# A change to a kernel

A Trainium2 kernel in Tile for eight cores. Each change is traced through the code before it is run; then its result is given, and at the end why.

## The inputs

From the reference program:

~~~python
D_MODEL = 2048
BATCH = 1
SEQ = 1024
DEPTH = 1
MEM_LEN = 256
MIX_WIDTH = D_MODEL
A_WIDTH = MIX_WIDTH // 2
A_HEAD_DIM = 128
A_HEADS = A_WIDTH // A_HEAD_DIM
CONV_K = 5
CHUNK = 64
B_WIDTH = MIX_WIDTH // 4
B_HEAD_DIM = 64
B_Q_HEADS = B_WIDTH // B_HEAD_DIM
B_KV_HEADS = B_Q_HEADS // 4
WINDOW = 128
C_WIDTH = MIX_WIDTH // 4
C_HEADS = 4
C_HEAD_DIM = C_WIDTH // C_HEADS
ROPE_THETA = 10000.0
EPS = 1e-6
IN_SIZES = (A_WIDTH, A_WIDTH, A_WIDTH, A_WIDTH, A_HEADS, A_HEADS, A_HEADS, A_HEADS,
            B_WIDTH, B_KV_HEADS * B_HEAD_DIM, B_KV_HEADS * B_HEAD_DIM, B_WIDTH,
            C_WIDTH, C_WIDTH)
IN_WIDTH = sum(IN_SIZES)
kernel_name = "hybrid_deltanet_swa_sink_memxattn_layer"
F32 = jnp.float32
_drawn_inputs = setup_float32
def setup_float32(seed: int = 0) -> dict:
    key = jax.random.key(0)
    ks = jax.random.split(key, 20)
    nrm = lambda k_, shape: jax.random.normal(k_, shape, F32)
    x = nrm(ks[0], (BATCH, SEQ, D_MODEL))
    mem = nrm(ks[1], (BATCH, MEM_LEN, D_MODEL))
    norm_w = 1.0 + 0.02 * nrm(ks[2], (DEPTH, D_MODEL))
    w_in = nrm(ks[3], (DEPTH, D_MODEL, IN_WIDTH)) * D_MODEL ** -0.5
    conv_w_a = nrm(ks[4], (DEPTH, CONV_K, 3 * A_WIDTH)) * CONV_K ** -0.5
    a_log_fwd = jnp.log(jax.random.uniform(ks[5], (DEPTH, A_HEADS), F32, 1.0, 16.0))
    a_log_bwd = jnp.log(jax.random.uniform(ks[6], (DEPTH, A_HEADS), F32, 1.0, 16.0))
    dt_f = jnp.exp(jax.random.uniform(ks[7], (DEPTH, A_HEADS), F32, jnp.log(1e-3), jnp.log(1e-1)))
    dt_b = jnp.exp(jax.random.uniform(ks[8], (DEPTH, A_HEADS), F32, jnp.log(1e-3), jnp.log(1e-1)))
    dt_bias_fwd = dt_f + jnp.log(-jnp.expm1(-dt_f))
    dt_bias_bwd = dt_b + jnp.log(-jnp.expm1(-dt_b))
    o_norm_a = 1.0 + 0.02 * nrm(ks[9], (DEPTH, A_HEAD_DIM))
    q_norm_b = 1.0 + 0.02 * nrm(ks[10], (DEPTH, B_HEAD_DIM))
    k_norm_b = 1.0 + 0.02 * nrm(ks[11], (DEPTH, B_HEAD_DIM))
    sink_b = 0.5 * nrm(ks[12], (DEPTH, B_Q_HEADS))
    mem_norm_w = 1.0 + 0.02 * nrm(ks[13], (DEPTH, D_MODEL))
    w_mem_kv = nrm(ks[14], (DEPTH, D_MODEL, 2 * C_WIDTH)) * D_MODEL ** -0.5
    q_norm_c = 1.0 + 0.02 * nrm(ks[15], (DEPTH, C_HEAD_DIM))
    k_norm_c = 1.0 + 0.02 * nrm(ks[16], (DEPTH, C_HEAD_DIM))
    w_out = nrm(ks[17], (DEPTH, MIX_WIDTH, D_MODEL)) * MIX_WIDTH ** -0.5
    return {"x": x, "mem": mem, "norm_w": norm_w, "w_in": w_in, "conv_w_a": conv_w_a,
            "a_log_fwd": a_log_fwd, "a_log_bwd": a_log_bwd, "dt_bias_fwd": dt_bias_fwd,
            "dt_bias_bwd": dt_bias_bwd, "o_norm_a": o_norm_a, "q_norm_b": q_norm_b,
            "k_norm_b": k_norm_b, "sink_b": sink_b, "mem_norm_w": mem_norm_w,
            "w_mem_kv": w_mem_kv, "q_norm_c": q_norm_c, "k_norm_c": k_norm_c, "w_out": w_out}
def setup_float32(seed=0):
    import zlib
    import numpy as np
    out = dict(_drawn_inputs(seed))
    spreads = {}
    factors = {'norm_w': 4.548,
     'o_norm_a': 22.56,
     'q_norm_b': 22.415,
     'k_norm_b': 23.25,
     'sink_b': 8.0,
     'mem_norm_w': 8.0,
     'q_norm_c': 8.0,
     'k_norm_c': 8.0}
    for name, (base, spread) in spreads.items():
        noise = np.random.default_rng([zlib.crc32(name.encode()), seed]).standard_normal(out[name].shape)
        drawn = base * np.exp(spread * noise) if base else spread * noise
        out[name] = __import__('jax').numpy.asarray(drawn.astype(out[name].dtype))
    for name, factor in factors.items():
        out[name] = (out[name] * factor).astype(out[name].dtype)
    return out
def setup_inputs():
    return {k: jnp.asarray(v).astype(jnp.bfloat16) for k, v in setup_float32(0).items()}
~~~

## The kernel

This version passes the check below. Parts that the changes do not touch are left out, as marked.

~~~python
import numpy as np
import ml_dtypes
from concourse import mybir, bass
A = mybir.AluOpType
F = mybir.ActivationFunctionType
DT = mybir.dt
BF, FH, FP = DT.bfloat16, DT.float16, DT.float32
X_AX = mybir.AxisListType.X
EPS = 1e-6
RG = [list(range(8))]
def input_shard_spec():
    return {}
def _consts():
    i = np.arange(128)
    p, m = i[:, None], i[None, :]
    c = {}
    c["ident"] = (p == m)
    c["ones"] = np.ones((128, 128))
    c["triF"] = (p <= m)
    c["triB"] = (p >= m)
    c["noff"] = -(p != m).astype(np.float32)
    c["bones"] = (p // 64 == m // 64)
    rot = np.zeros((128, 128))
    for b in (0, 64):
        for d in range(32):
            rot[b + d + 32, b + d] = -1.0
            rot[b + d, b + d + 32] = 1.0
    c["rot"] = rot
    names = list(c)
    cf = np.concatenate([np.asarray(c[n], np.float32) for n in names], 1).astype(np.float16)
    lv = []
    for k in range(7):
        b = 1 << k
        same = (p // (2 * b) == m // (2 * b))
        lv.append(same & ((p // b) % 2 == 0) & ((m // b) % 2 == 1))
        lv.append(same & ((p // b) % 2 == 1) & ((m // b) % 2 == 0))
    lv = np.concatenate([np.asarray(a, np.float32) for a in lv], 1).astype(np.float16)
    inv = 10000.0 ** (-np.arange(0, 64, 2, dtype=np.float64) / 64)
    ang = np.arange(1024)[None, :] * inv[i % 32][:, None]
    cs = np.stack([np.cos(ang), np.sin(ang)], 0).astype(np.float16)
    j = np.arange(384)[None, :]
    mid = (j >= p) & (j <= p + 256)
    left = mid & (j >= 128)
    right = mid & (j < 256)
    mk = np.stack([np.stack([left, mid, mid]), np.stack([mid, mid, right])])
    mk = np.where(mk, 0.0, -1e30).astype(ml_dtypes.bfloat16)
    g4 = np.tile(np.array([1, 1, -1, -1], np.float32), (128, 8))
    return names, cf, lv, cs, mk, g4
def kernel(tc, ins, outs):
    nc = tc.nc
    V, S, G, T = nc.vector, nc.scalar, nc.gpsimd, nc.tensor
    pid = nc.partition_id()
    half = pid % 2
    jj = pid // 2
    kvh = pid // 4
    ds = bass.ds
    x = ins["x"][0]
    w_in = ins["w_in"][0]
    out = outs[0][0]
    phase = {"cur": [], "gate": None}
    def act(*a, **k):
        r = S.activation(*a, **k)
        if phase["gate"] is not None:
            dep(r, phase["gate"])
        phase["cur"].append(r)
        return r
    def dep(later, earlier):
        tc.add_manual_dep(later.ins, earlier.ins.name,
                          mybir.DependencyInfo(mybir.DependencyClass.NoSync, mybir.DependencyReason.DATA),
                          reason="order")
    def act_set(name):
        r = S.preload_act_table_set(name)
        for e in phase["cur"]:
            dep(r, e)
        phase["cur"] = []
        phase["gate"] = r
    names, cf_np, lv_np, cs_np, mk_np, g4_np = _consts()
    with tc.sbuf_pool(name="sb", bufs=1) as sb, tc.psum_pool(name="ps", bufs=5) as pp:
        cur = {"p": sb, "cm": None}
        def st(shape, dtype, name, **k):
            p = k.pop("pool", None) or cur["p"]
            return p.tile(shape, dtype, name=name, tag=k.pop("tag", name), **k)
        def so(shape, dtype, name, **k):
            return st(shape, dtype, name, pool=sb, **k)
        def region(name):
            if cur["cm"] is not None:
                cur["cm"].__exit__(None, None, None)
                cur["cm"], cur["p"] = None, sb
            if name is not None:
                cur["cm"] = tc.tile_pool(name=name, bufs=1, reuse_waits="tile")
                cur["p"] = cur["cm"].__enter__()
        def fhalf(name, dtype=FH):
            return st([128, 1152], dtype, name, tag="h", bufs=4)
        def ffull(name):
            return st([128, 1152], FP, name, tag="f", bufs=2)
        def psa(name, dtype=FP):
            return pp.tile([128, 512 if dtype == FP else 1024], dtype, name=name, tag="a", bufs=5)
        def psb(name, dtype=FP):
            return pp.tile([128, 512 if dtype == FP else 1024], dtype, name=name, tag="b", bufs=3)
        def load(dst, src):
            nc.sync.dma_start(out=dst, in_=src)
        def col(v):
            return v.rearrange("(p o) -> p o", o=1)
        region("e1")
        nw = so([128, 16], BF, "nw")
        mnw = so([128, 16], BF, "mnw")
        cw = so([128, 15], BF, "cw")
# ... lines 108 to 111 left out
        wA = st([128, 16, 3, 128], BF, "wA")
        cf = so([128, 7, 128], FH, "cf")
        with nc.allow_non_contiguous_dma("small vectors"):
            load(nw[:], ins["norm_w"][0].rearrange("(k p) -> p k", p=128))
            for k in range(16):
                nc.sync.dma_start_transpose(out=xt[k][:], in_=x[:, k * 128:(k + 1) * 128])
                load(wA[:, k, :, :], w_in[k * 128:(k + 1) * 128, 0:3072].rearrange("p (c h j) -> p c h j", c=3, h=8)[:, :, ds(pid, 1), :].rearrange("p c h j -> p c (h j)"))
            load(cf[:].rearrange("p a b -> p (a b)"), nc.inline_tensor(cf_np, name="c_cf")[:, :])
            for c in range(3):
                load(cw[:, c * 5:(c + 1) * 5], ins["conv_w_a"][0, :, ds(pid * 128 + c * 1024, 128)].rearrange("k p -> p k"))
            wg = so([128, 16, 32], BF, "wg")
            load(wg[:], w_in[:, 4096:4128].rearrange("(k p) c -> p k c", p=128))
            def wload(name, off, n):
                t = so([128, 16, n], BF, name, tag="w4" if n == 128 else name, bufs=3 if n == 128 else 1)
                load(t[:], w_in[:, ds(off, n)].rearrange("(k p) c -> p k c", p=128))
                return t
            wvb = wload("wvb", kvh * 64 + 4768, 64)
            for i, n in enumerate(("dt_bias_fwd", "dt_bias_bwd", "a_log_fwd", "a_log_bwd")):
                load(gv[:, i:i + 1], ins[n][0:1, ds(pid, 1)].to_broadcast([128, 1]))
            g4 = so([128, 8, 4], FP, "g4")
            load(g4[:].rearrange("p a b -> p (a b)"), nc.inline_tensor(g4_np, name="c_g4")[:, :])
            memt = so([128, 16, 256], BF, "memt", tag="w8", bufs=2)
            for k in range(16):
                nc.sync.dma_start_transpose(out=memt[:, k, :], in_=ins["mem"][0, :, k * 128:(k + 1) * 128])
            load(mnw[:], ins["mem_norm_w"][0].rearrange("(k p) -> p k", p=128))
            wmk = so([128, 16, 2, 128], BF, "wmk", tag="w8", bufs=2)
            for c in range(2):
                load(wmk[:, :, c, :], ins["w_mem_kv"][0][:, ds(jj * 128 + c * 512, 128)].rearrange("(k p) c -> p k c", p=128))
            wkb = wload("wkb", kvh * 64 + 4640, 64)
            wqb = wload("wqb", jj * 128 + 4128, 128)
            wqc = wload("wqc", jj * 128 + 5408, 128)
            lv = so([128, 14, 128], FH, "lv")
            load(lv[:].rearrange("p a b -> p (a b)"), nc.inline_tensor(lv_np, name="c_lv")[:, :])
            load(vec[:, 0:1], col(ins["o_norm_a"][0]))
            load(vec[:, 1:2], col(ins["q_norm_c"][0]))
            load(vec[:, 2:3], col(ins["k_norm_c"][0]))
            for a in range(2):
# ... lines 149 to 151 left out
        C = {n: cf[:, i, :] for i, n in enumerate(names)}
        HS = [slice(0, 512), slice(512, 1024)]
        eps1 = so([128, 4], FP, "eps1")
# ... lines 155 to 160 left out
        xn = so([128, 16, 1024], BF, "xn")
# ... lines 162 to 179 left out
        rs = so([128, 1024], FP, "rs")
# ... lines 181 to 191 left out
        rsc = so([128, 8], FP, "rsc")
        act(rsc[:], psc[:, 0:8], F.Ln, bias=eps1[:, 0:1], scale=1.0 / 2048)
        act(rsc[:], rsc[:], F.Exp, scale=-0.5)
        cwf = st([128, 15], FP, "cwf")
        V.tensor_copy(cwf[:], cw[:])
        dg = st([128, 15, 128], FH, "dg")
        for i in (5, 6, 7, 8, 9, 0, 1, 2, 3, 4, 10, 11, 12, 13, 14):
            G.tensor_scalar(dg[:, i, :], C["ident"], cwf[:, i:i + 1], None, A.mult)
        wvg = so([128, 16, 68], BF, "wvg")
        V.tensor_copy(wvg[:, :, 64:68].unsqueeze(3), wg[:].rearrange("p k (g h) -> p k g h", g=4)[:, :, :, ds(pid, 1)])
        V.tensor_copy(wvg[:, :, 0:64], wvb[:])
        pad = [st([128, 1028], FH, f"pad{c}", tag="sg", bufs=4) for c in range(3)]
        for c in (1, 0, 2):
            V.memset(pad[c][:, 0:2], 0.0)
            V.memset(pad[c][:, 1026:1028], 0.0)
            for n in range(2):
                V.tensor_tensor(pad[c][:, 2 + n * 512:514 + n * 512], pq[c][n][:], rs[:, HS[n]], A.mult)
        gr = so([128, 8, 4], FP, "gr")
        vbuf = so([128, 10, 64], FH, "vbuf")
        V.memset(vbuf[:, 0, :], 0.0)
        V.memset(vbuf[:, 9, :], 0.0)
        for hh in range(2):
            pvg = psb(f"pvg{hh}")
            for t4 in range(4):
                t = hh * 4 + t4
                for k in range(16):
                    T.matmul(pvg[:, t4 * 68:t4 * 68 + 68], lhsT=xn[:, k, t * 128:(t + 1) * 128], rhs=wvg[:, k, :],
                             start=(k == 0), stop=(k == 15))
            v4 = pvg[:, 0:272].rearrange("p (t c) -> p t c", c=68)
            rb = rsc[:, hh * 4:hh * 4 + 4].unsqueeze(2)
            V.tensor_tensor(gr[:, hh * 4:hh * 4 + 4, :], v4[:, :, 64:68], rb.to_broadcast([128, 4, 4]), A.mult)
            V.tensor_tensor(vbuf[:, 1 + hh * 4:5 + hh * 4, :], v4[:, :, 0:64], rb.to_broadcast([128, 4, 64]), A.mult)
# ... lines 224 to 241 left out
        V.tensor_copy(gh[:], gr[:, :, 0:2])
        V.tensor_tensor(gl[:], gr[:, :, 0:2], gh[:], A.subtract)
        def conv(c):
            s = so([128, 1024], FH, "silu2") if c == 2 else st([128, 1024], FP, f"silu{c}")
            pcs = []
            for n in range(2):
                pc = psa(f"pc{c}{n}")
                for i in range(5):
                    T.matmul(pc[:], lhsT=dg[:, c * 5 + i, :], rhs=pad[c][:, n * 512 + i:n * 512 + i + 512],
                             start=(i == 0), stop=(i == 4))
                pcs.append(pc)
            return s, pcs
        sk_, pck = conv(1)
        D = []
        for d in range(2):
# ... lines 257 to 274 left out
            for hh in range(2):
# ... lines 276 to 285 left out
                G.affine_select(out=et[:], in_=et[:], pattern=[[0, 4], [sgn, 128]], compare_op=A.is_ge, fill=-30000.0,
                                base=0, channel_multiplier=-sgn)
                act(db[:, hh * 4:hh * 4 + 4, :].rearrange("p a b -> p (a b)"), et[:].rearrange("p a b -> p (a b)"), F.Exp)
            D.append(dict(eg=eg, db=db, kdc=kdc, egc=ge[:, 0, :], cd=ge[:, 1, :]))
        sq_, pcq = conv(0)
        act_set("silu_and_others")
        for n in range(2):
            act(sk_[:, HS[n]], pck[n][:], F.Silu)
        sv_, pcv = conv(2)
        for n in range(2):
            act(sq_[:, HS[n]], pcq[n][:], F.Silu)
        for n in range(2):
            act(sv_[:, HS[n]], pcv[n][:], F.Silu)
        act_set("natural_log_exp_and_others")
        nrm = {}
        for c, s in ((1, sk_), (0, sq_)):
            sq = st([128, 1024], BF, f"qsq{c}", tag="qsq", bufs=1)
            t = so([128, 1024], FH, f"nrm{c}")
            for n in range(2):
                S.activation(sq[:, HS[n]], s[:, HS[n]], F.Square)
                pn = psb(f"pn{c}{n}")
                T.matmul(pn[:], lhsT=C["ones"], rhs=sq[:, HS[n]], start=True, stop=True)
                r = st([128, 512], FP, f"rn{c}{n}", tag="rn", bufs=2)
                act(r[:], pn[:], F.Ln, bias=eps1[:, 0:1])
                act(r[:], r[:], F.Exp, scale=-0.5)
                V.tensor_tensor(t[:, HS[n]], s[:, HS[n]], r[:], A.mult)
            nrm[c] = t
        qT, kT, vT = nrm[0], nrm[1], sv_
        identb = C["ident"].unsqueeze(1).to_broadcast([128, 4, 128])
        def r3(ap, c=4):
            return ap.rearrange("p (c i) -> p c i", c=c)
        def chunk_setup():
            kkn = so([128, 8, 128], FH, "kkn", tag="mkT0", bufs=2)
            qkt = so([128, 8, 128], FH, "qkt", tag="mkT0", bufs=2)
# ... lines 320 to 348 left out
            for d in range(2):
# ... lines 350 to 356 left out
                V.tensor_tensor(qd[:], qT[:], dd["eg"][:], A.mult)
                dd.update(ak=ak, ke=ke, qd=qd, vtok=vtok)
        def inverse():
            for k in range(7):
                lev = []
                for d in range(2):
                    dd = D[d]
                    mkT = so([128, 8, 128], FH, f"mkT{d}_{k}", tag=f"mkT{d}", bufs=2)
                    E = V if k < 2 else G
                    E.tensor_tensor(mkT[:], dd["at"][:], lv[:, 2 * k + d, :].unsqueeze(1).to_broadcast([128, 8, 128]), A.mult)
                    Zn = so([128, 8, 128], FH, f"Z{d}_{k}", tag=f"Z{d}", bufs=2)
                    Xn = so([128, 8, 128], FH, f"X{d}_{k}", tag=f"X{d}", bufs=1) if k < 6 else None
                    yi = so([128, 8, 128], FH, f"Y{d}_{k}", tag=f"Y{d}", bufs=2) if k else None
                    lev.append((mkT, Zn, Xn, yi))
                if k == 0:
                    for d in range(2):
                        mkT, Zn, Xn, yi = lev[d]
                        V.tensor_tensor(Zn[:], mkT[:], C["ident"].unsqueeze(1).to_broadcast([128, 8, 128]), A.add)
                        py = psa(f"py{d}_0", FH)
                        for c in range(8):
                            T.transpose(py[:, c * 128:(c + 1) * 128], mkT[:, c, :], C["ident"])
                        V.tensor_tensor(Xn[:], r3(py[:], 8), C["ident"].unsqueeze(1).to_broadcast([128, 8, 128]), A.add)
                    yield 1
                else:
                    for d in range(2):
                        mkT, Zn, Xn, yi = lev[d]
                        for hh in range(2):
                            py = psa(f"py{d}{hh}_{k}")
                            for c4 in range(4):
                                T.matmul(py[:, c4 * 128:(c4 + 1) * 128], lhsT=mkT[:, hh * 4 + c4, :], rhs=D[d]["X"][:, hh * 4 + c4, :], start=True, stop=True)
                            V.tensor_tensor(yi[:, hh * 4:hh * 4 + 4, :], r3(py[:]), identb, A.add)
                    yield 1
                    for d in range(2):
                        mkT, Zn, Xn, yi = lev[d]
                        for hh in range(2):
                            pz = psa(f"pz{d}{hh}_{k}")
                            for c4 in range(4):
                                T.matmul(pz[:, c4 * 128:(c4 + 1) * 128], lhsT=yi[:, hh * 4 + c4, :], rhs=D[d]["Z"][:, hh * 4 + c4, :], start=True, stop=True)
                            S.activation(Zn[:, hh * 4:hh * 4 + 4, :].rearrange("p a b -> p (a b)"), pz[:], F.Copy)
                        if k < 6:
                            for hh in range(2):
                                px = psa(f"px{d}{hh}_{k}")
                                for c4 in range(4):
                                    T.matmul(px[:, c4 * 128:(c4 + 1) * 128], lhsT=D[d]["Z"][:, hh * 4 + c4, :], rhs=yi[:, hh * 4 + c4, :], start=True, stop=True)
                                if d == 0:
                                    S.activation(Xn[:, hh * 4:hh * 4 + 4, :].rearrange("p a b -> p (a b)"), px[:], F.Copy)
                                else:
                                    V.tensor_copy(Xn[:, hh * 4:hh * 4 + 4, :].rearrange("p a b -> p (a b)"), px[:])
                    yield 1
                for d in range(2):
                    D[d]["X"], D[d]["Z"] = lev[d][2], lev[d][1]
        def operators():
            for d in range(2):
                dd = D[d]
                dd["uw"] = [so([128, 4, 2, 128], FH, f"uw{d}{q}", tag=f"Y{d}", bufs=2) for q in range(2)]
                dd["qp"] = so([128, 8, 128], FH, f"qp{d}", tag=f"mkT{d}", bufs=2)
                dd["npm"] = so([128, 8, 128], FH, f"npm{d}", tag=f"mkT{d}", bufs=2)
            order = [(0, 0), (1, 1), (0, 1), (1, 0)]
            for d, hh in order:
                dd = D[d]
                for q in range(2):
                    pu = psa(f"pu{d}{hh}{q}")
                    for c2 in range(2):
                        c = hh * 4 + q * 2 + c2
                        for a, rhs in enumerate((dd["vtok"], dd["ke"])):
                            T.matmul(pu[:, (c2 * 2 + a) * 128:(c2 * 2 + a + 1) * 128], lhsT=dd["Z"][:, c, :], rhs=rhs[:, c, :], start=True, stop=True)
                    dst = dd["uw"][hh][:, q * 2:q * 2 + 2, :, :].rearrange("p a b c -> p (a b c)")
                    if q == 0:
                        S.activation(dst, pu[:], F.Copy)
                    else:
                        V.tensor_copy(dst, pu[:])
            yield 1
            for d, hh in order:
                dd = D[d]
                for q in range(2):
                    pu = psa(f"pw{d}{hh}{q}")
                    c0 = hh * 4 + q * 2
                    for c2 in range(2):
                        T.matmul(pu[:, c2 * 256:(c2 + 1) * 256], lhsT=dd["uw"][hh][:, q * 2 + c2, 1, :], rhs=dd["ak"][:, c0 + c2, :, :].rearrange("p a b -> p (a b)"), start=True, stop=True)
                    p4 = pu[:].rearrange("p (c a b) -> p c a b", c=2, a=2)
                    V.tensor_tensor(dd["qp"][:, c0:c0 + 2, :], dd["qd"][:, c0 * 128:c0 * 128 + 256].rearrange("p (c b) -> p c b", c=2), p4[:, :, 0, :], A.subtract)
                    S.activation(dd["npm"][:, c0:c0 + 2, :], p4[:, :, 1, :], F.Copy, scale=-1.0)
            yield 1
        R = {}
        def xnh(k, off, n):
            return xn[:, k, ds(off, n)]
        def mem_prep():
            mnwf = so([128, 16], FP, "mnwf")
            G.tensor_copy(mnwf[:], mnw[:])
            msq = st([128, 16, 256], BF, "msq")
            G.tensor_tensor(msq[:], memt[:], memt[:], A.mult)
            for k in range(16):
                G.tensor_scalar(memt[:, k, :], memt[:, k, :], mnwf[:, k:k + 1], None, A.mult)
            n = 8
            while n >= 2:
                G.tensor_tensor(msq[:, 0:n, :], msq[:, 0:n, :], msq[:, n:2 * n, :], A.add)
                n //= 2
            msr = so([128, 2, 256], BF, "msr")
            G.tensor_copy(msr[:], msq[:, 0:2, :])
            R["msr"] = msr
            wkd = so([128, 16, 128], BF, "wkd", tag="w4", bufs=3)
            for a in range(2):
                G.tensor_copy(wkd[:, :, a * 64:(a + 1) * 64], wkb[:])
            R["wkd"] = wkd
        def side():
            msr, wkd = R["msr"], R["wkd"]
            csq = st([128, 2, 1152], FH, "csq")
            cst = nc.inline_tensor(cs_np.transpose(1, 0, 2).copy(), name="c_cs")
            load(csq[:, :, 0:512], cst[:, :, ds(half * 512, 512)])
            load(csq[:, :, 512:1152], cst[:, :, ds(half * 384, 640)])
# ... lines 467 to 500 left out
            for k in range(16):
                T.matmul(pc[:], lhsT=wqc[:, k, :], rhs=xnh(k, half * 512, 512), start=(k == 0), stop=(k == 15))
                if k % 8 == 7:
                    yield
            V.tensor_tensor(qc[:, 0:512], pc[:], rs[:, ds(half * 512, 512)], A.mult)
            pm = psb("pm")
            for i in range(2):
                T.matmul(pm[:, 0:256], lhsT=C["ones"], rhs=msr[:, i, :], start=(i == 0), stop=(i == 1))
            for t in range(2):
                for i in range(2):
                    T.matmul(pm[:, 256 + t:257 + t], lhsT=msr[:, i, t * 128:(t + 1) * 128], rhs=C["ones"][:, 0:1], start=(i == 0), stop=(i == 1))
            rsm = so([128, 258], FP, "rsm")
            act(rsm[:], pm[:, 0:258], F.Ln, bias=eps1[:, 0:1], scale=1.0 / 2048)
            act(rsm[:], rsm[:], F.Exp, scale=-0.5)
            rb = ffull("rb")
            for o, n in ((0, 512), (512, 512), (1024, 128)):
                pn = psb(f"pnb{o}")
# ... lines 518 to 521 left out
            pmk = psb("pmk")
            for k in range(16):
                T.matmul(pmk[:, 0:256], lhsT=wmk[:, k, 0, :], rhs=memt[:, k, :], start=(k == 0), stop=(k == 15))
            for t in range(2):
                for k in range(16):
                    T.matmul(pmk[:, 256 + t * 128:384 + t * 128], lhsT=memt[:, k, t * 128:(t + 1) * 128], rhs=wmk[:, k, 1, :], start=(k == 0), stop=(k == 15))
                yield
            V.tensor_tensor(qc[:, 512:768], pmk[:, 0:256], rsm[:, 0:256], A.mult)
            vc = st([128, 2, 128], FH, "vc")
            V.tensor_tensor(vc[:], pmk[:, 256:512].rearrange("p (t b) -> p t b", t=2), rsm[:, 256:258].unsqueeze(2).to_broadcast([128, 2, 128]), A.mult)
            qbn = fhalf("qbn")
            V.scalar_tensor_tensor(qbn[:, 0:512], qb[:, 0:512], vecf[:, 3:4], rb[:, 0:512], A.mult, A.mult)
            V.scalar_tensor_tensor(qbn[:, 512:1152], qb[:, 512:1152], vecf[:, 4:5], rb[:, 512:1152], A.mult, A.mult)
            sqc = fhalf("sqc", BF)
# ... lines 536 to 559 left out
            kwin = st([128, 768], FH, "kwin")
            V.tensor_copy(kwin[:], kbuf[:, ds(half * 128, 768)])
            vwin = st([128, 6, 64], FH, "vwin")
            V.tensor_copy(vwin[:], vbuf[:, ds(half * 4, 6), :])
            yield
            sc_c = 128 ** -0.5
# ... lines 566 to 615 left out
            def b_out(i):
                p = psb(f"pob{i}")
                for h in range(2):
                    for t in range(3):
                        T.matmul(p[h * 64:(h + 1) * 64, 0:128], lhsT=vwin[:, i + t, :],
                                 rhs=pBTs[2 * i + h][:, t * 128:(t + 1) * 128], start=(t == 0), stop=(t == 2))
                S.activation(ob[:, i * 128:(i + 1) * 128], p[:, 0:128], F.Copy)
# ... lines 623 to 630 left out
            def c_out():
                p = psb("poc")
                for m in range(2):
                    T.matmul(p[:].rearrange("p (t b) -> p t b", t=4), lhsT=vc[:, m, :], rhs=pCT[:, :, m, :], start=(m == 0), stop=(m == 1))
                S.activation(oc[:], p[:], F.Copy)
# ... lines 636 to 651 left out
            b_out(3)
            yield
            act_set("silu_and_others")
            zs = so([128, 2, 512], FH, "zs")
            mbc = so([128, 2, 512], FH, "mbc")
            for a, (w, o_) in enumerate(((wzb, ob), (wzc, oc))):
                pz_ = psb(f"pz{a}")
                for k in range(16):
                    T.matmul(pz_[:], lhsT=w[:, k, :], rhs=xnh(k, half * 512, 512), start=(k == 0), stop=(k == 15))
                    if k % 8 == 7:
                        yield
                V.tensor_tensor(zs[:, a, :], pz_[:], rs[:, ds(half * 512, 512)], A.mult)
                act(zs[:, a, :], zs[:, a, :], F.Silu)
                G.tensor_tensor(mbc[:, a, :], o_[:], zs[:, a, :], A.mult)
            R["mbc"] = mbc
            gz = so([128, 1024], FH, "gz")
            for n in range(2):
                pz_ = psb(f"pza{n}")
                for k in range(16):
                    T.matmul(pz_[:], lhsT=wza[:, k, :], rhs=xn[:, k, HS[n]], start=(k == 0), stop=(k == 15))
                    if k % 8 == 7:
                        yield
                V.tensor_tensor(gz[:, HS[n]], pz_[:], rs[:, HS[n]], A.mult)
                act(gz[:, HS[n]], gz[:, HS[n]], F.Silu)
            R["gz"] = gz
            act_set("natural_log_exp_and_others")
            yield
        region("bc")
        for stage in (chunk_setup, inverse, operators):
            for n in stage() or ():
                pass
        mem_prep()
        for _ in side():
            pass
        gz, mbc, wo = R["gz"], R["mbc"], R["wo"]
# ... lines 687 to 768 left out
~~~

## The check

Each version is built for the chip and then run in the instruction-level simulator with its race detector on. The run must end, and the outputs must be finite and agree with the reference within bounds. A version can fail by a data race, a semaphore race, a deadlock, NaN or inf, wrong values, a read of memory that it has not written, or a refusal by the build. The simulator fills memory that was never written with NaN and refuses most reads of bytes that still belong to an earlier tile. Tile gives a tile its slot at its first write; tiles of one tag take their slots in the order in which the code first writes them, while other ready work may be reordered; a deadlock over slots is found when the kernel is built.

## Change 1, to the kernel above

~~~diff
--- before.py
+++ after.py
@@ -75,7 +75,8 @@
         phase["cur"] = []
         phase["gate"] = r
     names, cf_np, lv_np, cs_np, mk_np, g4_np = _consts()
-    with tc.sbuf_pool(name="sb", bufs=1) as sb, tc.psum_pool(name="ps", bufs=5) as pp:
+    with tc.sbuf_pool(name="sb", bufs=1) as sb, tc.psum_pool(name="ps", bufs=5) as pp, \
+            tc.manual_schedule(engines={mybir.EngineType.Pool}):
         cur = {"p": sb, "cm": None}
         def st(shape, dtype, name, **k):
             p = k.pop("pool", None) or cur["p"]
@@ -115,33 +116,33 @@
             load(nw[:], ins["norm_w"][0].rearrange("(k p) -> p k", p=128))
             for k in range(16):
                 nc.sync.dma_start_transpose(out=xt[k][:], in_=x[:, k * 128:(k + 1) * 128])
-                load(wA[:, k, :, :], w_in[k * 128:(k + 1) * 128, 0:3072].rearrange("p (c h j) -> p c h j", c=3, h=8)[:, :, ds(pid, 1), :].rearrange("p c h j -> p c (h j)"))
-            load(cf[:].rearrange("p a b -> p (a b)"), nc.inline_tensor(cf_np, name="c_cf")[:, :])
-            for c in range(3):
-                load(cw[:, c * 5:(c + 1) * 5], ins["conv_w_a"][0, :, ds(pid * 128 + c * 1024, 128)].rearrange("k p -> p k"))
+                G.dma_start(out=wA[:, k, :, :], in_=w_in[k * 128:(k + 1) * 128, 0:3072].rearrange("p (c h j) -> p c h j", c=3, h=8)[:, :, ds(pid, 1), :].rearrange("p c h j -> p c (h j)"))
+                if k == 3:
+                    load(cf[:].rearrange("p a b -> p (a b)"), nc.inline_tensor(cf_np, name="c_cf")[:, :])
+                    for c in range(3):
+                        load(cw[:, c * 5:(c + 1) * 5], ins["conv_w_a"][0, :, ds(pid * 128 + c * 1024, 128)].rearrange("k p -> p k"))
             wg = so([128, 16, 32], BF, "wg")
             load(wg[:], w_in[:, 4096:4128].rearrange("(k p) c -> p k c", p=128))
             def wload(name, off, n):
-                t = so([128, 16, n], BF, name, tag="w4" if n == 128 else name, bufs=3 if n == 128 else 1)
+                t = so([128, 16, n], BF, name, tag="w4" if n == 128 else name, bufs=4 if n == 128 else 1)
                 load(t[:], w_in[:, ds(off, n)].rearrange("(k p) c -> p k c", p=128))
                 return t
-            wvb = wload("wvb", kvh * 64 + 4768, 64)
             for i, n in enumerate(("dt_bias_fwd", "dt_bias_bwd", "a_log_fwd", "a_log_bwd")):
                 load(gv[:, i:i + 1], ins[n][0:1, ds(pid, 1)].to_broadcast([128, 1]))
             g4 = so([128, 8, 4], FP, "g4")
             load(g4[:].rearrange("p a b -> p (a b)"), nc.inline_tensor(g4_np, name="c_g4")[:, :])
-            memt = so([128, 16, 256], BF, "memt", tag="w8", bufs=2)
-            for k in range(16):
-                nc.sync.dma_start_transpose(out=memt[:, k, :], in_=ins["mem"][0, :, k * 128:(k + 1) * 128])
+            lv = so([128, 10, 128], FH, "lv")
+            load(lv[:].rearrange("p a b -> p (a b)"), nc.inline_tensor(lv_np[:, 0:1280].copy(), name="c_lv")[:, :])
+            wkb = wload("wkb", kvh * 64 + 4640, 64)
+            wqb = wload("wqb", jj * 128 + 4128, 128)
+            memn = st([128, 2, 2048], BF, "memn")
+            load(memn[:], ins["mem"][0].rearrange("(t p) d -> p t d", p=128))
             load(mnw[:], ins["mem_norm_w"][0].rearrange("(k p) -> p k", p=128))
+            wqc = wload("wqc", jj * 128 + 5408, 128)
             wmk = so([128, 16, 2, 128], BF, "wmk", tag="w8", bufs=2)
             for c in range(2):
                 load(wmk[:, :, c, :], ins["w_mem_kv"][0][:, ds(jj * 128 + c * 512, 128)].rearrange("(k p) c -> p k c", p=128))
-            wkb = wload("wkb", kvh * 64 + 4640, 64)
-            wqb = wload("wqb", jj * 128 + 4128, 128)
-            wqc = wload("wqc", jj * 128 + 5408, 128)
-            lv = so([128, 14, 128], FH, "lv")
-            load(lv[:].rearrange("p a b -> p (a b)"), nc.inline_tensor(lv_np, name="c_lv")[:, :])
+            wvb = wload("wvb", kvh * 64 + 4768, 64)
             load(vec[:, 0:1], col(ins["o_norm_a"][0]))
             load(vec[:, 1:2], col(ins["q_norm_c"][0]))
             load(vec[:, 2:3], col(ins["k_norm_c"][0]))
@@ -196,10 +197,14 @@
         V.tensor_copy(cwf[:], cw[:])
         dg = st([128, 15, 128], FH, "dg")
         for i in (5, 6, 7, 8, 9, 0, 1, 2, 3, 4, 10, 11, 12, 13, 14):
-            G.tensor_scalar(dg[:, i, :], C["ident"], cwf[:, i:i + 1], None, A.mult)
-        wvg = so([128, 16, 68], BF, "wvg")
-        V.tensor_copy(wvg[:, :, 64:68].unsqueeze(3), wg[:].rearrange("p k (g h) -> p k g h", g=4)[:, :, :, ds(pid, 1)])
-        V.tensor_copy(wvg[:, :, 0:64], wvb[:])
+            V.tensor_scalar(dg[:, i, :], C["ident"], cwf[:, i:i + 1], None, A.mult)
+        wkd = so([128, 16, 128], BF, "wkd", tag="w4", bufs=4)
+        for a in range(2):
+            G.tensor_copy(wkd[:, :, a * 64:(a + 1) * 64], wkb[:])
+        identbf = so([128, 128], BF, "identbf")
+        V.tensor_copy(identbf[:], C["ident"])
+        wgc = st([128, 16, 4], BF, "wgc")
+        V.tensor_copy(wgc[:].unsqueeze(3), wg[:].rearrange("p k (g h) -> p k g h", g=4)[:, :, :, ds(pid, 1)])
         pad = [st([128, 1028], FH, f"pad{c}", tag="sg", bufs=4) for c in range(3)]
         for c in (1, 0, 2):
             V.memset(pad[c][:, 0:2], 0.0)
@@ -207,20 +212,12 @@
             for n in range(2):
                 V.tensor_tensor(pad[c][:, 2 + n * 512:514 + n * 512], pq[c][n][:], rs[:, HS[n]], A.mult)
         gr = so([128, 8, 4], FP, "gr")
-        vbuf = so([128, 10, 64], FH, "vbuf")
-        V.memset(vbuf[:, 0, :], 0.0)
-        V.memset(vbuf[:, 9, :], 0.0)
-        for hh in range(2):
-            pvg = psb(f"pvg{hh}")
-            for t4 in range(4):
-                t = hh * 4 + t4
-                for k in range(16):
-                    T.matmul(pvg[:, t4 * 68:t4 * 68 + 68], lhsT=xn[:, k, t * 128:(t + 1) * 128], rhs=wvg[:, k, :],
-                             start=(k == 0), stop=(k == 15))
-            v4 = pvg[:, 0:272].rearrange("p (t c) -> p t c", c=68)
-            rb = rsc[:, hh * 4:hh * 4 + 4].unsqueeze(2)
-            V.tensor_tensor(gr[:, hh * 4:hh * 4 + 4, :], v4[:, :, 64:68], rb.to_broadcast([128, 4, 4]), A.mult)
-            V.tensor_tensor(vbuf[:, 1 + hh * 4:5 + hh * 4, :], v4[:, :, 0:64], rb.to_broadcast([128, 4, 64]), A.mult)
+        pgt = psb("pgt")
+        for t in range(8):
+            for k in range(16):
+                T.matmul(pgt[:, t * 4:t * 4 + 4], lhsT=xn[:, k, t * 128:(t + 1) * 128], rhs=wgc[:, k, :],
+                         start=(k == 0), stop=(k == 15))
+        V.tensor_tensor(gr[:], pgt[:, 0:32].rearrange("p (t c) -> p t c", c=4), rsc[:].unsqueeze(2).to_broadcast([128, 8, 4]), A.mult)
         bias4 = so([128, 4], FP, "bias4")
         V.memset(bias4[:, 2:4], 0.0)
         V.tensor_copy(bias4[:, 0:2], gv[:, 0:2])
@@ -242,7 +239,7 @@
         V.tensor_copy(gh[:], gr[:, :, 0:2])
         V.tensor_tensor(gl[:], gr[:, :, 0:2], gh[:], A.subtract)
         def conv(c):
-            s = so([128, 1024], FH, "silu2") if c == 2 else st([128, 1024], FP, f"silu{c}")
+            s = so([128, 1024], FH, "silu2") if c == 2 else st([128, 1024], FH, f"silu{c}")
             pcs = []
             for n in range(2):
                 pc = psa(f"pc{c}{n}")
@@ -251,7 +248,28 @@
                              start=(i == 0), stop=(i == 4))
                 pcs.append(pc)
             return s, pcs
-        sk_, pck = conv(1)
+        act_set("silu_and_others")
+        sil = {}
+        for c in (1, 0, 2):
+            sil[c], pcs = conv(c)
+            for n in range(2):
+                act(sil[c][:, HS[n]], pcs[n][:], F.Silu)
+        act_set("natural_log_exp_and_others")
+        nrm = {}
+        def l2norm(c):
+            s = sil[c]
+            sq = st([128, 1024], BF, f"qsq{c}", tag="qsq", bufs=1)
+            t = so([128, 1024], FH, f"nrm{c}")
+            for n in range(2):
+                S.activation(sq[:, HS[n]], s[:, HS[n]], F.Square)
+                pn = psb(f"pn{c}{n}")
+                T.matmul(pn[:], lhsT=C["ones"], rhs=sq[:, HS[n]], start=True, stop=True)
+                r = st([128, 512], FP, f"rn{c}{n}", tag="rn", bufs=2)
+                act(r[:], pn[:], F.Ln, bias=eps1[:, 0:1])
+                act(r[:], r[:], F.Exp, scale=-0.5)
+                V.tensor_tensor(t[:, HS[n]], s[:, HS[n]], r[:], A.mult)
+            nrm[c] = t
+        l2norm(1)
         D = []
         for d in range(2):
             tri = C["triF"] if d == 0 else C["triB"]
@@ -287,36 +305,15 @@
                                 base=0, channel_multiplier=-sgn)
                 act(db[:, hh * 4:hh * 4 + 4, :].rearrange("p a b -> p (a b)"), et[:].rearrange("p a b -> p (a b)"), F.Exp)
             D.append(dict(eg=eg, db=db, kdc=kdc, egc=ge[:, 0, :], cd=ge[:, 1, :]))
-        sq_, pcq = conv(0)
-        act_set("silu_and_others")
-        for n in range(2):
-            act(sk_[:, HS[n]], pck[n][:], F.Silu)
-        sv_, pcv = conv(2)
-        for n in range(2):
-            act(sq_[:, HS[n]], pcq[n][:], F.Silu)
-        for n in range(2):
-            act(sv_[:, HS[n]], pcv[n][:], F.Silu)
-        act_set("natural_log_exp_and_others")
-        nrm = {}
-        for c, s in ((1, sk_), (0, sq_)):
-            sq = st([128, 1024], BF, f"qsq{c}", tag="qsq", bufs=1)
-            t = so([128, 1024], FH, f"nrm{c}")
-            for n in range(2):
-                S.activation(sq[:, HS[n]], s[:, HS[n]], F.Square)
-                pn = psb(f"pn{c}{n}")
-                T.matmul(pn[:], lhsT=C["ones"], rhs=sq[:, HS[n]], start=True, stop=True)
-                r = st([128, 512], FP, f"rn{c}{n}", tag="rn", bufs=2)
-                act(r[:], pn[:], F.Ln, bias=eps1[:, 0:1])
-                act(r[:], r[:], F.Exp, scale=-0.5)
-                V.tensor_tensor(t[:, HS[n]], s[:, HS[n]], r[:], A.mult)
-            nrm[c] = t
+        l2norm(0)
+        sv_ = sil[2]
         qT, kT, vT = nrm[0], nrm[1], sv_
         identb = C["ident"].unsqueeze(1).to_broadcast([128, 4, 128])
         def r3(ap, c=4):
             return ap.rearrange("p (c i) -> p c i", c=c)
         def chunk_setup():
-            kkn = so([128, 8, 128], FH, "kkn", tag="mkT0", bufs=2)
-            qkt = so([128, 8, 128], FH, "qkt", tag="mkT0", bufs=2)
+            kkn = so([128, 8, 128], FH, "kkn", tag="mkT0", bufs=3)
+            qkt = so([128, 8, 128], FH, "qkt", tag="mkT0", bufs=3)
             ktok = so([128, 8, 128], FH, "ktok")
             vtok = so([128, 8, 128], FH, "vtok")
             for hh in range(2):
@@ -357,17 +354,23 @@
                 V.tensor_tensor(qd[:], qT[:], dd["eg"][:], A.mult)
                 dd.update(ak=ak, ke=ke, qd=qd, vtok=vtok)
         def inverse():
-            for k in range(7):
+            mks = {}
+            def mask(k, E):
+                for d in range(2):
+                    mkT = so([128, 8, 128], FH, f"mkT{d}_{k}", tag=f"mkT{d}", bufs=3)
+                    E.tensor_tensor(mkT[:], D[d]["at"][:], lv[:, 2 * k + d, :].unsqueeze(1).to_broadcast([128, 8, 128]), A.mult)
+                    mks[d, k] = mkT
+            mask(0, V)
+            for k in (2, 3, 4):
+                mask(k, G)
+            mask(1, V)
+            for k in range(5):
                 lev = []
                 for d in range(2):
-                    dd = D[d]
-                    mkT = so([128, 8, 128], FH, f"mkT{d}_{k}", tag=f"mkT{d}", bufs=2)
-                    E = V if k < 2 else G
-                    E.tensor_tensor(mkT[:], dd["at"][:], lv[:, 2 * k + d, :].unsqueeze(1).to_broadcast([128, 8, 128]), A.mult)
                     Zn = so([128, 8, 128], FH, f"Z{d}_{k}", tag=f"Z{d}", bufs=2)
-                    Xn = so([128, 8, 128], FH, f"X{d}_{k}", tag=f"X{d}", bufs=1) if k < 6 else None
+                    Xn = so([128, 8, 128], FH, f"X{d}_{k}", tag=f"X{d}", bufs=1)
                     yi = so([128, 8, 128], FH, f"Y{d}_{k}", tag=f"Y{d}", bufs=2) if k else None
-                    lev.append((mkT, Zn, Xn, yi))
+                    lev.append((mks[d, k], Zn, Xn, yi))
                 if k == 0:
                     for d in range(2):
                         mkT, Zn, Xn, yi = lev[d]
@@ -376,7 +379,6 @@
                         for c in range(8):
                             T.transpose(py[:, c * 128:(c + 1) * 128], mkT[:, c, :], C["ident"])
                         V.tensor_tensor(Xn[:], r3(py[:], 8), C["ident"].unsqueeze(1).to_broadcast([128, 8, 128]), A.add)
-                    yield 1
                 else:
                     for d in range(2):
                         mkT, Zn, Xn, yi = lev[d]
@@ -385,7 +387,6 @@
                             for c4 in range(4):
                                 T.matmul(py[:, c4 * 128:(c4 + 1) * 128], lhsT=mkT[:, hh * 4 + c4, :], rhs=D[d]["X"][:, hh * 4 + c4, :], start=True, stop=True)
                             V.tensor_tensor(yi[:, hh * 4:hh * 4 + 4, :], r3(py[:]), identb, A.add)
-                    yield 1
                     for d in range(2):
                         mkT, Zn, Xn, yi = lev[d]
                         for hh in range(2):
@@ -393,24 +394,48 @@
                             for c4 in range(4):
                                 T.matmul(pz[:, c4 * 128:(c4 + 1) * 128], lhsT=yi[:, hh * 4 + c4, :], rhs=D[d]["Z"][:, hh * 4 + c4, :], start=True, stop=True)
                             S.activation(Zn[:, hh * 4:hh * 4 + 4, :].rearrange("p a b -> p (a b)"), pz[:], F.Copy)
-                        if k < 6:
-                            for hh in range(2):
-                                px = psa(f"px{d}{hh}_{k}")
-                                for c4 in range(4):
-                                    T.matmul(px[:, c4 * 128:(c4 + 1) * 128], lhsT=D[d]["Z"][:, hh * 4 + c4, :], rhs=yi[:, hh * 4 + c4, :], start=True, stop=True)
-                                if d == 0:
-                                    S.activation(Xn[:, hh * 4:hh * 4 + 4, :].rearrange("p a b -> p (a b)"), px[:], F.Copy)
-                                else:
-                                    V.tensor_copy(Xn[:, hh * 4:hh * 4 + 4, :].rearrange("p a b -> p (a b)"), px[:])
-                    yield 1
+                        for hh in range(2):
+                            px = psa(f"px{d}{hh}_{k}")
+                            for c4 in range(4):
+                                T.matmul(px[:, c4 * 128:(c4 + 1) * 128], lhsT=D[d]["Z"][:, hh * 4 + c4, :], rhs=yi[:, hh * 4 + c4, :], start=True, stop=True)
+                            if d == 0 or hh == 0:
+                                S.activation(Xn[:, hh * 4:hh * 4 + 4, :].rearrange("p a b -> p (a b)"), px[:], F.Copy)
+                            else:
+                                V.tensor_copy(Xn[:, hh * 4:hh * 4 + 4, :].rearrange("p a b -> p (a b)"), px[:])
                 for d in range(2):
                     D[d]["X"], D[d]["Z"] = lev[d][2], lev[d][1]
+                yield 1
+            for b in (32, 64):
+                prs = [(2 * q, 2 * q + 1) for q in range(64 // b)]
+                blk = lambda i: slice(i * b, (i + 1) * b)
+                jobs = [(0, hi, lo) for lo, hi in prs] + [(1, lo, hi) for lo, hi in prs]
+                py = psa(f"pyj{b}")
+                for c in range(8):
+                    for d, r, q in jobs:
+                        T.matmul(py[blk(r), c * b:(c + 1) * b], lhsT=D[d]["at"][:, c, blk(r)], rhs=D[d]["X"][:, c, blk(q)], start=True, stop=True)
+                yc = so([128, 8, b], FH, f"yj{b}")
+                V.tensor_copy(yc[:].rearrange("p a b -> p (a b)"), py[:, 0:8 * b])
+                pz = psa(f"pzj{b}")
+                for c in range(8):
+                    for d, r, q in jobs:
+                        T.matmul(pz[blk(q), c * b:(c + 1) * b], lhsT=yc[:, c, :], rhs=D[d]["Z"][:, c, blk(r)], start=True, stop=True)
+                px = None
+                if b == 32:
+                    px = psa(f"pxj{b}")
+                    for c in range(8):
+                        for d, r, q in jobs:
+                            T.matmul(px[blk(r), c * b:(c + 1) * b], lhsT=D[d]["Z"][:, c, blk(r)], rhs=yc[:, c, :], start=True, stop=True)
+                for d, r, q in jobs:
+                    S.activation(D[d]["Z"][blk(q), :, blk(r)], pz[blk(q), 0:8 * b].rearrange("p (c i) -> p c i", c=8), F.Copy)
+                    if px is not None:
+                        V.tensor_copy(D[d]["X"][blk(r), :, blk(q)], px[blk(r), 0:8 * b].rearrange("p (c i) -> p c i", c=8))
+                yield 1
         def operators():
             for d in range(2):
                 dd = D[d]
                 dd["uw"] = [so([128, 4, 2, 128], FH, f"uw{d}{q}", tag=f"Y{d}", bufs=2) for q in range(2)]
-                dd["qp"] = so([128, 8, 128], FH, f"qp{d}", tag=f"mkT{d}", bufs=2)
-                dd["npm"] = so([128, 8, 128], FH, f"npm{d}", tag=f"mkT{d}", bufs=2)
+                dd["qp"] = so([128, 8, 128], FH, f"qp{d}", tag=f"mkT{d}", bufs=3)
+                dd["npm"] = so([128, 8, 128], FH, f"npm{d}", tag=f"mkT{d}", bufs=3)
             order = [(0, 0), (1, 1), (0, 1), (1, 0)]
             for d, hh in order:
                 dd = D[d]
@@ -437,29 +462,29 @@
                     V.tensor_tensor(dd["qp"][:, c0:c0 + 2, :], dd["qd"][:, c0 * 128:c0 * 128 + 256].rearrange("p (c b) -> p c b", c=2), p4[:, :, 0, :], A.subtract)
                     S.activation(dd["npm"][:, c0:c0 + 2, :], p4[:, :, 1, :], F.Copy, scale=-1.0)
             yield 1
-        R = {}
+        R = {"wkd": wkd}
         def xnh(k, off, n):
             return xn[:, k, ds(off, n)]
         def mem_prep():
-            mnwf = so([128, 16], FP, "mnwf")
-            G.tensor_copy(mnwf[:], mnw[:])
-            msq = st([128, 16, 256], BF, "msq")
-            G.tensor_tensor(msq[:], memt[:], memt[:], A.mult)
-            for k in range(16):
-                G.tensor_scalar(memt[:, k, :], memt[:, k, :], mnwf[:, k:k + 1], None, A.mult)
-            n = 8
-            while n >= 2:
-                G.tensor_tensor(msq[:, 0:n, :], msq[:, 0:n, :], msq[:, n:2 * n, :], A.add)
-                n //= 2
-            msr = so([128, 2, 256], BF, "msr")
-            G.tensor_copy(msr[:], msq[:, 0:2, :])
-            R["msr"] = msr
-            wkd = so([128, 16, 128], BF, "wkd", tag="w4", bufs=3)
-            for a in range(2):
-                G.tensor_copy(wkd[:, :, a * 64:(a + 1) * 64], wkb[:])
-            R["wkd"] = wkd
+            ms = so([128, 2], FP, "ms")
+            for t in range(2):
+                dump = st([128, 2048], BF, f"dump{t}", tag="dump", bufs=1)
+                S.activation(dump[:], memn[:, t, :], F.Square, accum_out=ms[:, t:t + 1])
+            act(ms[:], ms[:], F.Ln, bias=eps1[:, 0:1], scale=1.0 / 2048)
+            act(ms[:], ms[:], F.Exp, scale=-0.5)
+            for t in range(2):
+                V.tensor_scalar(memn[:, t, :], memn[:, t, :], ms[:, t:t + 1], None, A.mult)
+            memt = so([128, 16, 256], BF, "memt", tag="w8", bufs=2)
+            for t in range(2):
+                for q in range(2):
+                    p = psb(f"pmt{t}{q}", BF)
+                    for k in range(8):
+                        T.transpose(p[:, k * 128:(k + 1) * 128], memn[:, t, (q * 8 + k) * 128:(q * 8 + k + 1) * 128], identbf[:])
+                    V.tensor_copy(memt[:, q * 8:q * 8 + 8, t * 128:(t + 1) * 128], p[:].rearrange("p (k i) -> p k i", k=8))
+            R["memt"] = memt
+            G.tensor_tensor(wmk[:].rearrange("p k a b -> p k (a b)"), wmk[:].rearrange("p k a b -> p k (a b)"), mnw[:].unsqueeze(2).to_broadcast([128, 16, 256]), A.mult)
         def side():
-            msr, wkd = R["msr"], R["wkd"]
+            wkd, memt = R["wkd"], R["memt"]
             csq = st([128, 2, 1152], FH, "csq")
             cst = nc.inline_tensor(cs_np.transpose(1, 0, 2).copy(), name="c_cs")
             load(csq[:, :, 0:512], cst[:, :, ds(half * 512, 512)])
@@ -503,15 +528,6 @@
                 if k % 8 == 7:
                     yield
             V.tensor_tensor(qc[:, 0:512], pc[:], rs[:, ds(half * 512, 512)], A.mult)
-            pm = psb("pm")
-            for i in range(2):
-                T.matmul(pm[:, 0:256], lhsT=C["ones"], rhs=msr[:, i, :], start=(i == 0), stop=(i == 1))
-            for t in range(2):
-                for i in range(2):
-                    T.matmul(pm[:, 256 + t:257 + t], lhsT=msr[:, i, t * 128:(t + 1) * 128], rhs=C["ones"][:, 0:1], start=(i == 0), stop=(i == 1))
-            rsm = so([128, 258], FP, "rsm")
-            act(rsm[:], pm[:, 0:258], F.Ln, bias=eps1[:, 0:1], scale=1.0 / 2048)
-            act(rsm[:], rsm[:], F.Exp, scale=-0.5)
             rb = ffull("rb")
             for o, n in ((0, 512), (512, 512), (1024, 128)):
                 pn = psb(f"pnb{o}")
@@ -526,9 +542,9 @@
                 for k in range(16):
                     T.matmul(pmk[:, 256 + t * 128:384 + t * 128], lhsT=memt[:, k, t * 128:(t + 1) * 128], rhs=wmk[:, k, 1, :], start=(k == 0), stop=(k == 15))
                 yield
-            V.tensor_tensor(qc[:, 512:768], pmk[:, 0:256], rsm[:, 0:256], A.mult)
+            V.tensor_copy(qc[:, 512:768], pmk[:, 0:256])
             vc = st([128, 2, 128], FH, "vc")
-            V.tensor_tensor(vc[:], pmk[:, 256:512].rearrange("p (t b) -> p t b", t=2), rsm[:, 256:258].unsqueeze(2).to_broadcast([128, 2, 128]), A.mult)
+            V.tensor_copy(vc[:].rearrange("p t b -> p (t b)"), pmk[:, 256:512])
             qbn = fhalf("qbn")
             V.scalar_tensor_tensor(qbn[:, 0:512], qb[:, 0:512], vecf[:, 3:4], rb[:, 0:512], A.mult, A.mult)
             V.scalar_tensor_tensor(qbn[:, 512:1152], qb[:, 512:1152], vecf[:, 4:5], rb[:, 512:1152], A.mult, A.mult)
@@ -559,6 +575,14 @@
             V.tensor_tensor(kbuf[:, 128:768], qcs[:, 512:1152], rsn[:, 512:1152], A.add)
             kwin = st([128, 768], FH, "kwin")
             V.tensor_copy(kwin[:], kbuf[:, ds(half * 128, 768)])
+            vbuf = st([128, 10, 64], FH, "vbuf")
+            G.memset(vbuf[:, 0, :], 0.0)
+            G.memset(vbuf[:, 9, :], 0.0)
+            pv = psb("pv")
+            for t in range(8):
+                for k in range(16):
+                    T.matmul(pv[:, t * 64:t * 64 + 64], lhsT=xn[:, k, t * 128:(t + 1) * 128], rhs=wvb[:, k, :], start=(k == 0), stop=(k == 15))
+            V.tensor_tensor(vbuf[:, 1:9, :], pv[:].rearrange("p (t c) -> p t c", c=64), rsc[:].unsqueeze(2).to_broadcast([128, 8, 64]), A.mult)
             vwin = st([128, 6, 64], FH, "vwin")
             V.tensor_copy(vwin[:], vbuf[:, ds(half * 4, 6), :])
             yield
@@ -651,30 +675,25 @@
             yield
             b_out(3)
             yield
-            act_set("silu_and_others")
-            zs = so([128, 2, 512], FH, "zs")
-            mbc = so([128, 2, 512], FH, "mbc")
-            for a, (w, o_) in enumerate(((wzb, ob), (wzc, oc))):
+            zs = so([128, 4, 512], FH, "zs")
+            for a, (w, rhs, r) in enumerate((
+                    (wzb, lambda k: xnh(k, half * 512, 512), rs[:, ds(half * 512, 512)]),
+                    (wzc, lambda k: xnh(k, half * 512, 512), rs[:, ds(half * 512, 512)]),
+                    (wza, lambda k: xn[:, k, HS[0]], rs[:, HS[0]]),
+                    (wza, lambda k: xn[:, k, HS[1]], rs[:, HS[1]]))):
                 pz_ = psb(f"pz{a}")
                 for k in range(16):
-                    T.matmul(pz_[:], lhsT=w[:, k, :], rhs=xnh(k, half * 512, 512), start=(k == 0), stop=(k == 15))
-                    if k % 8 == 7:
-                        yield
-                V.tensor_tensor(zs[:, a, :], pz_[:], rs[:, ds(half * 512, 512)], A.mult)
+                    T.matmul(pz_[:], lhsT=w[:, k, :], rhs=rhs(k), start=(k == 0), stop=(k == 15))
+                V.tensor_tensor(zs[:, a, :], pz_[:], r, A.mult)
+            act_set("silu_and_others")
+            mbc = so([128, 2, 512], FH, "mbc")
+            for a in range(4):
                 act(zs[:, a, :], zs[:, a, :], F.Silu)
-                G.tensor_tensor(mbc[:, a, :], o_[:], zs[:, a, :], A.mult)
+            act_set("natural_log_exp_and_others")
+            for a, o_ in enumerate((ob, oc)):
+                V.tensor_tensor(mbc[:, a, :], o_[:], zs[:, a, :], A.mult)
             R["mbc"] = mbc
-            gz = so([128, 1024], FH, "gz")
-            for n in range(2):
-                pz_ = psb(f"pza{n}")
-                for k in range(16):
-                    T.matmul(pz_[:], lhsT=wza[:, k, :], rhs=xn[:, k, HS[n]], start=(k == 0), stop=(k == 15))
-                    if k % 8 == 7:
-                        yield
-                V.tensor_tensor(gz[:, HS[n]], pz_[:], rs[:, HS[n]], A.mult)
-                act(gz[:, HS[n]], gz[:, HS[n]], F.Silu)
-            R["gz"] = gz
-            act_set("natural_log_exp_and_others")
+            R["gz"] = zs[:, 2:4, :].rearrange("p a b -> p (a b)")
             yield
         region("bc")
         for stage in (chunk_setup, inverse, operators):
~~~

### Trace

**Step 1. The hunks, in order.**
- The `with` adds `tc.manual_schedule(engines={mybir.EngineType.Pool})`, so Pool keeps code order.
- Loads: `wA` moves to the `G` queue; `w4` goes to bufs=4; `lv` shrinks to 10 masks; `memn` [128, 2, 2048] BF is new through `st`; `memt` leaves the load phase; `wvb` moves later.
- `dg` moves to Vector; `wkd` is built early; `identbf` and `wgc` are new; `wvg` goes.
- `pvg0/1` become one `pgt`, tag "b", 32 columns.
- `conv`, Silu and `l2norm` are reordered; `silu0/1` become FH.
- `kkn`/`qkt`: tag `mkT0`, bufs=3.
- `inverse`: all masks are built first by `mask(k, E)` in tags `mkT0`/`mkT1`, bufs=3; there are five levels, then joins for b = 32 and 64.
- `qp`/`npm`: bufs=3.
- `mem_prep` is rewritten around `memn`, `dump`, `memt` and a scaled `wmk`.
- `side`: `pm`/`rsm` go, `vbuf` is built here, and the gates use one `zs` [128, 4, 512].

**Step 2. Loads and the new gate path.** `lv` holds masks 0 to 9; the largest index is `2 * k + d` = 2·4+1 = 9. The slice `lv_np[:, 0:1280]` is 10·128 columns. This fits. `wgc` is written by the Vector copy from `wg` before the `pgt` matmuls read it. Each group in `pgt` runs 16 matmuls to its end before the next starts, in disjoint columns 4t to 4t+3, so a later `start` clears only written-bits of finished columns. The bank holds 32 of 512 fp32 columns. Closed.

**Step 3. Silu and l2norm order.** `sil[c], pcs = conv(c)` for c = 1, 0, 2 reads `pad[c]` and `dg`, both written above. Tag "a" has five slots and six `pc` tiles; the sixth waits for `pc10`, which the Silu of `conv(1)` reads without needing a later tile. `l2norm(1)` runs before the `D` loop, `l2norm(0)` after it; `nrm[0]`, `nrm[1]` and `sv_ = sil[2]` exist before `qT, kT, vT`. Closed.

**Step 4. The masks and their slots.** The lines are:
`mask(0, V)`, `for k in (2, 3, 4): mask(k, G)`, `mask(1, V)`, each allocating `tag=f"mkT{d}", bufs=3` and writing at once.
First writes in tag `mkT0` therefore come as `kkn`, `qkt`, `mkT0_0`, `mkT0_2`, `mkT0_3`, `mkT0_4`, `mkT0_1`. In tag `mkT1` the mask order is the same: 0, 2, 3, 4, 1.

Do five masks pass through three slots? Take d = 0, with slots s0, s1, s2.
- `kkn` takes s0, `qkt` s1, `mkT0_0` s2.
- `mkT0_2` and `mkT0_3` take s0 and s1 once the readers of `kkn` and `qkt` end. Those readers sit in left-out lines of `chunk_setup`; assume they end.
- `mkT0_4` needs a third slot. The readers of `mkT0_0` are level 0: the `Zn` add and the eight `T.transpose(py...)`. Level 0 needs only `mkT0_0`, so s2 becomes free and `mkT0_4` takes it.
- `mkT0_1` now needs a slot. The three are held by `mkT0_2`, `mkT0_3` and `mkT0_4`.

**Step 5. Can any of those three be released before `mkT0_1` is written?** The reader of `mkT0_2` is the `py` matmul of level 2: `lhsT=mkT[:, hh * 4 + c4, :], rhs=D[d]["X"][...]`. At level 2, `D[0]["X"]` is `X0_1`, set by `D[d]["X"], D[d]["Z"] = lev[d][2], lev[d][1]` after level 1. `X0_1` is written from `px`, which multiplies by `yi` of level 1, which comes from the `py` of level 1 with `lhsT` = `mks[0, 1]`, which is `mkT0_1`. The readers of `mkT0_3` and `mkT0_4` lie further along the same chain.
So `mkT0_1` waits for a slot of 2, 3 or 4; each is released only after level 2 or later; level 2 needs level 1; level 1 needs `mkT0_1`. This is a cycle.

**Step 6. Could reordering avoid it?** `mask(1, V)` is on Vector and only Pool is fixed, so in data terms it could run ahead of the Pool masks. But tiles of one tag get their slots in the order in which the code first writes them, and the code writes `mkT0_4` before `mkT0_1`. The early write is barred. Tag `mkT1` repeats the cycle without any help from `kkn`. The count for the order that would fit shows the difference: 0, 1, 2, then 3 after 0, then 4 after 1. Here the order is not that. The finding stands: a deadlock over slots, on every schedule.

**Step 7. `memn` across the region change.** `memn = st([128, 2, 2048], BF, "memn")` is allocated while `cur["p"]` is a region pool; `region("e1")` was the last printed call before it. The printed driver calls `region("bc")`, which runs `cur["cm"].__exit__`, and then `mem_prep()`, which reads `memn[:, t, :]` and writes `dump` from the new pool. Does `memn` outlive its pool? Nothing printed keeps it, and no load repeats it. If `dump` or a tile before it falls on `memn`'s bytes, the result is a further wait cycle or a read of released bytes. Which one depends on builder behaviour that the Trainium skill does not say. This is a second fault, likely but less fixed in form.

**Step 8. Joins.** For b = 32, `prs` is [(0,1),(2,3)], and `jobs` covers r = 1, 3, 0, 2, so `py[blk(r), ...]` fills all four 32-partition quadrants in columns 0 to 255. Outputs start at partitions 0, 32, 64 and 96, which the Trainium skill's TensorE page allows as column tiles. For b = 64 they start at 0 and 64, in columns 0 to 511. Each product is a single `start`/`stop` matmul, so nothing accumulates across a cleared bank. `X` is block diagonal at that point, so `at[:, c, blk(r)]` against `X[:, c, blk(q)]` picks the block of at at rows q, columns r. Algebra and shapes close.

**Step 9. The rest.** `pmt` tiles are BF with 1024 columns, one 2 KiB bank, and eight transposes fill it with whole aligned pairs. Pool touches only SBUF: `wkd`, `wmk`, `vbuf` edges. `pv` uses 8·64 = 512 fp32 columns, one bank; `wvb` and `rsc` come from the `sb` pool. `zs[:, 2:4, :]` replaces `gz` with 1024 columns. Nothing here fails.

**Step 10. Weighing.** The slot cycle of steps 4 to 6 follows from printed lines alone, holds in both tags and on every schedule, and is met when slots are assigned in the build. The `memn` lifetime is second, since its form depends on placement. The forecast is that the build should find a deadlock over the `mkT0`/`mkT1` slots.

Verdict before the run: it deadlocks (chance of passing: 4 in 100).

### Result

The version deadlocked.

~~~text
concourse.bass_interp.DeadlockException: Deadlock detected!
Tile mkT0_1_880 (needed by I-881, InstTensorTensor from kernel.py::361) is waiting for a slot of tag 'mkT0' of pool 'sb' (bufs=3); all of that tag's slots are held by mkT0_2_868, mkT0_3_872, mkT0_4_876.
Tile mkT1_1_882 (needed by I-883, InstTensorTensor from kernel.py::361) is waiting for a slot of tag 'mkT1' of pool 'sb' (bufs=3); all of that tag's slots are held by mkT1_2_870, mkT1_3_874, mkT1_4_878.
If the tiles on a line above must be live at the same time, raise bufs= for their tag or give some of them another tag.
Core 0, ins I-796, BassTilePoolBoundary (release boundary of pool e1) from kernel.py::88 deadlocked waiting for instruction I-1502, InstMatmult from kernel.py::482 to complete in instruction I-796
Core 0, ins I-796, BassTilePoolBoundary (release boundary of pool e1) from kernel.py::88 deadlocked waiting for instruction I-1477, InstMatmult from kernel.py::482 to complete in instruction I-796
Core 0, ins I-796, BassTilePoolBoundary (release boundary of pool e1) from kernels/tile_own_d6e94
~~~

## Trying a fix

Steps 4 to 6 found this fault: `mkT0_1_880` and `mkT1_1_882`, written at line 361, lack slots while masks 2, 3 and 4 hold all three. The repair must put mask 1's first write before theirs; `bufs=4` would only buy space.

~~~diff
--- before.py
+++ after.py
@@ -362,7 +362,7 @@
                     mks[d, k] = mkT
             mask(0, V)
+            mask(1, V)
             for k in (2, 3, 4):
                 mask(k, G)
-            mask(1, V)
             for k in range(5):
                 lev = []
~~~

Masks 0, 1 and 2 fill three slots; mask 3 follows level 0 and mask 4 follows level 1. Neither level needs the Pool masks or Pool work written after them, so Pool's fixed order closes no cycle, and no space is added. A hidden risk remains: `memn` of pool `e1` is read at line 482 after `region("bc")`. If `dump` lands on its bytes, another cycle shows. The boundary line alone does not prove one, so passing is somewhat likelier than not. Chance of passing: 62 in 100.

The patched version deadlocked.

~~~text
concourse.bass_interp.DeadlockException: Deadlock detected!
Core 0, ins I-796, BassTilePoolBoundary (release boundary of pool e1) from kernel.py::88 deadlocked waiting for instruction I-1502, InstMatmult from kernel.py::482 to complete in instruction I-796
Core 0, ins I-796, BassTilePoolBoundary (release boundary of pool e1) from kernel.py::88 deadlocked waiting for instruction I-1477, InstMatmult from kernel.py::482 to complete in instruction I-796
Core 0, ins I-796, BassTilePoolBoundary (release boundary of pool e1) from kernels/tile_own_d6e94
~~~

### A second try, on top of the first

The slot lines are gone, so mask order was the first fault; the fault it hid, raised as a risk in step 7, now shows. `e1`'s release boundary, I-796, waits for matmuls I-1477 and I-1502 from line 482, the transposes that read `memn`. `memn` comes from `st` in `e1`, but `mem_prep()` runs after `region("bc")`. Its Square writes `dump` in `bc`; that yields `ms`, which scales `memn` for the transposes. A `bc` tile ahead of them on `memn`'s bytes, likely `dump`, must wait for those same transposes. The message is cut, so which tile stays unproven. The repair must end `memn`'s use before `region("bc")`. Moving the call does so without 8 KiB more in `sb`; Square's scratch goes into `memt`, so `e1` gains no `dump`.

~~~diff
--- before.py
+++ after.py
@@ -468,12 +468,11 @@
         def mem_prep():
             ms = so([128, 2], FP, "ms")
+            memt = so([128, 16, 256], BF, "memt", tag="w8", bufs=2)
             for t in range(2):
-                dump = st([128, 2048], BF, f"dump{t}", tag="dump", bufs=1)
-                S.activation(dump[:], memn[:, t, :], F.Square, accum_out=ms[:, t:t + 1])
+                S.activation(memt[:, t * 8:t * 8 + 8, :].rearrange("p k i -> p (k i)"), memn[:, t, :], F.Square, accum_out=ms[:, t:t + 1])
             act(ms[:], ms[:], F.Ln, bias=eps1[:, 0:1], scale=1.0 / 2048)
             act(ms[:], ms[:], F.Exp, scale=-0.5)
             for t in range(2):
                 V.tensor_scalar(memn[:, t, :], memn[:, t, :], ms[:, t:t + 1], None, A.mult)
-            memt = so([128, 16, 256], BF, "memt", tag="w8", bufs=2)
             for t in range(2):
                 for q in range(2):
@@ -696,9 +695,9 @@
             R["gz"] = zs[:, 2:4, :].rearrange("p a b -> p (a b)")
             yield
+        mem_prep()
         region("bc")
         for stage in (chunk_setup, inverse, operators):
             for n in stage() or ():
                 pass
-        mem_prep()
         for _ in side():
             pass
~~~

Every printed use of `memn` now precedes `region("bc")`, so no `bc` tile can stand between it and its transposes. `memt` is 16·256 BF, two halves of 2048; the transposed copies overwrite the squares after them. Tag `w8` still has two tiles for two slots in the printed lines, and no pool grows. Pool scales `wmk` before the masks and needs only loads. Left-out users of `w8` or of other `e1` tiles, and a numerical fault not yet reached, remain as risks. Chance of passing: 77 in 100.

The patched version passed the check.

The run confirms that both faults are gone; on a chip the patched version was not run. The two patches together cure both faults and keep the five early masks. It gives up some freedom: Pool, in code order, scales `wmk` before the masks. The `memt` scratch was not tested apart from the moved call. Both tries say "must" too strictly. By the slot count, a fourth slot in each mask tag would also end the mask cycle, since `mkT0_1` could follow `mkT0_0`, at the cost of space. By the rule of overlapping tiles, `memn` placed in `sb` would also end the second cycle, for 8 KiB more in `sb`. Neither was run.

## Why change 1 failed

Two rules decide the case. Tiles of one tag take their slots in the code's write order, as the check states; before the change each mask was allocated and written inside its own level.

The second fault rests on another rule: of tiles that overlap, the later one waits for the last use of the earlier one on its bytes. The readers of an `e1` tile after `region("bc")` must therefore not need, directly or through what they wait for, a `bc` tile on that tile's bytes. Before the change the memory input lay in `sb`, as `memt`. The second run shows that this cycle deadlocks by itself once the masks are in order; `dump` as its link stays likely. The mask cycle alone was not run.

On a chip. The build stops while the instructions are being ordered, so no program exists and nothing reaches a chip.

The trace in hindsight. The forecast was right, by the real cause: steps 4 to 6, in both tags. Step 7 is false at "Nothing printed keeps it": the release boundary of `e1` waits for the `memn` transposes. So its open choice between a wait cycle and a read of released bytes falls to the wait cycle, as the second run showed. In the patched version `mem_prep()` runs before `region("bc")`, and `dump` is gone. Step 4 assumed that the left-out readers of `kkn` and `qkt` end; the listed holders fit that.

To carry over. When tiles of one tag are prepared ahead of the loop that uses them, compare their write order with the order in which their readers can finish, and count the slots held when the first-needed tile is written. When a pool is closed before a tile's last reader, check whether that reader, directly or through what it waits for, needs a tile of a later pool on the same bytes.
